# A change to a kernel

A Trainium2 kernel in raw Bass. Each change is traced through the code before it is run; then its result is given, and at the end why.

## The inputs

From the reference program:

~~~python
D_MODEL = 1024
BATCH = 1
SEQ = 1024
DEPTH = 1
DEC_BATCH = 1
DEC_SEQ = 512
PAST_LEN = 128
D_MIX = D_MODEL
D_RWKV = D_MIX // 2
RWKV_HEAD = 64
RWKV_HEADS = D_RWKV // RWKV_HEAD
D_HGRN = D_MIX - D_RWKV
HGRN_HEAD = 128
HGRN_HEADS = D_HGRN // HGRN_HEAD
DECAY_LORA = 64
AAA_LORA = 64
GATE_LORA = 128
HGRN_CHUNK = 32
N_GROUPS = 4
EXPERTS_PER_GROUP = 8
N_EXPERTS = N_GROUPS * EXPERTS_PER_GROUP
TOP_K_IN_GROUP = 2
D_EXPERT = 512
MOE_BLOCK = 128
NORM_EPS = 1e-6
HGRN_NORM_EPS = 1e-5
LNX_EPS = RWKV_HEAD * 1e-5
C_R = 0
C_K = C_R + D_RWKV
C_V = C_K + D_RWKV
C_WD = C_V + D_RWKV
C_AD = C_WD + 2 * DECAY_LORA
C_GD = C_AD + 2 * AAA_LORA
C_RWKV_END = C_GD + GATE_LORA
C_Q = C_RWKV_END
C_F = C_Q + D_HGRN
C_I = C_F + 2 * D_HGRN
C_G = C_I + D_HGRN
D_IN = C_G + D_HGRN
kernel_name = "hymba_rwkv7_hgrn2_hmoe_encoder"
~~~

The reference program's inputs, by name, type and shape:

~~~text
x_prompt: float32 [1, 1024, 1024]
x_sample: float32 [1, 512, 1024]
norm1_w: float32 [1, 1024]
w_in: float32 [1, 1024, 4480]
mu_shift: float32 [1, 1920]
rwkv_w0: float32 [1, 2, 512]
rwkv_w2: float32 [1, 2, 64, 512]
rwkv_a0: float32 [1, 2, 512]
rwkv_a2: float32 [1, 2, 64, 512]
rwkv_g2: float32 [1, 128, 512]
rwkv_k_k: float32 [1, 512]
rwkv_k_a: float32 [1, 512]
rwkv_r_k: float32 [1, 8, 64]
rwkv_lnx_w: float32 [1, 512]
rwkv_lnx_b: float32 [1, 512]
hgrn_lb: float32 [2, 2, 512]
hgrn_gnorm_w: float32 [1, 128]
w_out: float32 [1, 1024, 1024]
norm2_w: float32 [1, 1024]
router_group_w: float32 [1, 1024, 4]
router_group_b: float32 [1, 4]
router_expert_w: float32 [1, 1024, 32]
router_expert_b: float32 [1, 32]
moe_w_gate: float32 [1, 32, 1024, 512]
moe_w_up: float32 [1, 32, 1024, 512]
moe_w_down: float32 [1, 32, 512, 1024]
final_norm_w: float32 [1024]
~~~

## The kernel

This version passes the check below. Parts that the changes do not touch are left out, as marked.

~~~python
from contextlib import ExitStack
import numpy as np
import concourse.bass as bass
from concourse import mybir
F32 = mybir.dt.float32
I32 = mybir.dt.int32
U32 = mybir.dt.uint32
ALU = mybir.AluOpType
ACT = mybir.ActivationFunctionType
AX_X = mybir.AxisListType.X
P = 128
D = 1024
KT = D // P
SEQ_P, SEQ_S = 1024, 512
T = SEQ_P + SEQ_S
SPAN = 512
SPANS = T // SPAN
TILES = T // P
# ... lines 19 to 21 left out
RH = 64
PAIRS = DR // P
# ... lines 24 to 48 left out
    last = SEQ_P // CH - 1
    return last - c if c <= last else last + CHUNKS - c
WAY = (slice(None), slice(None, None, -1))
class Marks:
    def __init__(self, sem, names, base=0):
        self.sem, self.names, self.base, self.k = sem, names.split(), base, 0
    def inc(self, name):
        assert self.names[self.k] == name, (self.names[self.k], name)
        self.k = (self.k + 1) % len(self.names)
        return self.sem, 1
    def ago(self, name, step, back):
        return None if isinstance(step, int) and step < back else self.at(name, step - back)
    def at(self, name, step):
        return self.sem, step * len(self.names) + (self.base + self.names.index(name) + 1)
# ... lines 63 to 73 left out
class Kernel:
# ... lines 75 to 78 left out
    def sem(self, name):
        handle = self.nc.alloc_semaphore(name)
        self.spent.append(handle)
        return handle
# ... lines 83 to 89 left out
            self.ident = sb("ident", [P, P])
            self.headsum = sb("headsum", [P, P])
# ... lines 92 to 148 left out
    def waits(self, eng, *waits):
        for w in waits:
            if w is not None:
                eng.wait_ge(*w)
    def hold_sp(self, sp, *waits):
        self.waits(sp, *waits)
    def hold_pe(self, pe, *waits):
        self.waits(pe, *waits)
# ... lines 157 to 165 left out
    def constants(self):
        nc = self.nc
        made = self.sem("const_made")
        with nc.Block() as block:
            @block.gpsimd
            def _(pool):
                nc.gpsimd.memset(self.ident[:], 0.0).then_inc(made, 1)
                nc.gpsimd.memset(self.headsum[:], 1.0).then_inc(made, 1)
# ... lines 174 to 177 left out
                nc.gpsimd.affine_select(out=self.headsum[:, 0:RH], in_=self.headsum[:, 0:RH], compare_op=ALU.is_gt,
                                        fill=0.0, base=RH, pattern=[[0, RH]], channel_multiplier=-1).then_inc(made, 1)
                nc.gpsimd.affine_select(out=self.headsum[:, RH:], in_=self.headsum[:, RH:], compare_op=ALU.is_ge,
                                        fill=0.0, base=-RH, pattern=[[0, RH]], channel_multiplier=1).then_inc(made, 1)
                pool.wait_ge(made, 6)
    def norm_in(self):
        nc = self.nc
        RING = 4
        with ExitStack() as ctx:
# ... lines 187 to 189 left out
            ss, rs = (sb("n_" + n, [P, TILES]) for n in ("ss", "rs"))
# ... lines 191 to 195 left out
            act_r = Marks(self.sem("n_act_scaled"), "root scaled")
            dve = Marks(self.sem("n_dve_inverse"), "meansq inverse")
            dve_t = Marks(self.sem("n_dve_turned"), "turned")
# ... lines 199 to 202 left out
            with nc.Block() as block:
                @block.sync
                def _(sp):
                    def load(t):
                        self.waits(sp, act_r.ago("scaled", t, RING))
# ... lines 208 to 216 left out
                def _(eng):
                    def squares(t):
                        self.waits(eng, (x_loaded[t % RING], (t // RING + 1) * 16), act_q.ago("squares", t, 1))
# ... lines 220 to 222 left out
                    for t in range(TILES):
# ... lines 224 to 226 left out
                        nc.scalar.activation(rs[:, t:t + 1], rs[:, t:t + 1], ACT.Sqrt).then_inc(*act_r.inc("root"))
                        self.waits(eng, dve.at("inverse", t), pe.ago("transposed", t, RING))
# ... lines 229 to 231 left out
                def _(eng):
                    eng.wait_ge(w_loaded, 16)
                    def turned(t):
                        self.waits(eng, pe.at("transposed", t))
                        nc.vector.tensor_tensor(self.hT[:, :, t * P:(t + 1) * P],
                                                pt[t % 2][:].rearrange("p (c k) -> p c k", c=KT),
                                                w[:].unsqueeze(2).broadcast_to((P, KT, P)),
                                                ALU.mult).then_inc(*dve_t.inc("turned"))
                    for t in range(TILES):
# ... lines 241 to 243 left out
                        self.waits(eng, act_r.at("root", t))
                        nc.vector.reciprocal(rs[:, t:t + 1], rs[:, t:t + 1]).then_inc(*dve.inc("inverse"))
# ... lines 246 to 249 left out
                def _(eng):
                    for t in range(TILES):
                        self.waits(eng, act_r.at("scaled", t), dve_t.ago("turned", t, 2))
                        for c in range(KT):
                            last = nc.tensor.transpose(pt[t % 2][:, c * P:(c + 1) * P],
                                                       xs[t % RING][:, c * P:(c + 1) * P], self.ident[:])
# ... lines 256 to 261 left out
    def project_rwkv(self):
# ... lines 263 to 265 left out
        at = [s * SPAN if s < SEQ_P // SPAN else s * SPAN + 2 for s in range(SPANS)]
        W = T + 2
        with ExitStack() as ctx:
            sb = lambda n, s, dt=F32: ctx.enter_context(nc.sbuf_tensor(n, s, dt))
            psum = lambda n: ctx.enter_context(nc.psum_tensor(n, [P, SPAN], F32))
            wcol = self.r_wcol
            raw = [sb(f"r_raw{q}", [P, PAD]) for q in range(3)]
            mixed = [[sb(f"r_mix{u}{q}", [P, W]) for q in range(3)] for u in range(2)]
            nbr = sb("r_nbr", [P, W])
            tanh_w, low_a, sig_g = (sb(n, [P, W]) for n in ("r_tanhw", "r_lowa", "r_sigg"))
# ... lines 276 to 281 stand in the diff
            e_in, e_out, e_prev = (sb(n, [P, SPAN]) for n in ("r_e_in", "r_e_out", "r_e_prev"))
            ksum = sb("r_ksum", [P, SPAN])
# ... lines 284 to 290 left out
            k_k, k_a, oka, r_k = (sb(n, [P, PAIRS]) for n in ("r_kkw", "r_kaw", "r_oka", "r_rk"))
            pp = [psum(f"r_pp{s}") for s in range(3)]
            pl = [psum(f"r_pl{s}") for s in range(2)]
            pg, pv, pn = psum("r_pg"), psum("r_pv"), psum("r_pn")
# ... lines 295 to 300 left out
            stored = {n: self.sem("r_stored_" + n) for n in ("kb0", "kb1", "ar0", "ar1", "dc", "g", "v", "b")}
            pe_proj = Marks(self.sem("r_pe_proj"), "p0 p1 p2 p3 p4 p5 p6 p7 p8")
# ... lines 303 to 311 stand in the diff
            pool_aux = Marks(self.sem("r_pool_aux"), "gx0 gx1 b0 b1")
# ... lines 313 to 318 stand in the diff
            def col(g, q):
                return 12 + q if g == 0 else (g - 1) + (1, 2, 0)[q] * PAIRS
            with nc.Block() as block:
                @block.sync
                def _(sp):
                    with nc.allow_non_contiguous_dma(reason="small weights, channel-major"):
                        for dst, src in ((mu[:], a["mu_shift"][0].rearrange("(t p) -> p t", p=P)),
                                         (k_k[:], a["rwkv_k_k"][0].rearrange("(t p) -> p t", p=P)),
# ... lines 327 to 383 left out
                    for j in range(PAIRS):
                        for s in range(SPANS):
# ... lines 386 to 394 left out
                    for u in range(2):
                        sp.wait_ge(hg_stored[u], 16 * GATED * SPANS // 2)
# ... lines 397 to 399 left out
                def _(eng):
                    def proj(g, q):
                        for s in range(SPANS):
                            k = 3 * q + s
                            waits = [(w_loaded[q], g * 16 + 16)] if s == 0 else []
                            if k >= 3:
                                waits.append(act_ev.at(f"e{k - 3}", g))
                            elif g:
                                waits.append(act_ev.at(f"e{k + 6}", g - 1))
                            if waits:
                                self.hold_pe(eng, *waits)
                            for c in range(KT):
# ... lines 412 to 425 stand in the diff
                        if s == 0:
                            self.hold_pe(eng, (low_loaded[u], (j - u) * 24 + 48))
                        for d in range(2):
                            r = slice(64 * d, 64 * d + 64)
                            self.hold_pe(eng, act_aux.at("sg0", n) if d else act_aux.at("sg1", n - 1) if n else
# ... lines 431 to 433 left out
                            if n or d:
                                self.hold_pe(eng, act_aux.at("a0", n) if d else act_aux.at("a1", n - 1))
                            nc.tensor.matmul(pl[1][:], low[u][1][r, :], low_a[r, t], start=True, stop=True
                                             ).then_inc(*pe_aux.inc(f"A{d}"))
                        if n:
                            self.hold_pe(eng, dve_aux.at("bonus", n - 1), act_aux.at("v", n - 1))
                        nc.tensor.matmul(pg[:], low[u][2][:], sig_g[:, t], start=True, stop=True
                                         ).then_inc(*pe_aux.inc("G"))
                        if s == 0:
                            self.hold_pe(eng, dve_mix.at("mixed1", j + 1))
                        for i in range(SPAN // P):
                            last = nc.tensor.transpose(pv[:, i * P:(i + 1) * P],
                                                       mixed[1 - u][1][:, at[s] + i * P:at[s] + (i + 1) * P],
                                                       self.ident[:])
                        last.then_inc(*pe_aux.inc("V"))
                    def aux_b(j, s):
                        n = 3 * j + s
                        self.hold_pe(eng, dve_aux.at("kr", n), act_aux.at("g", n))
                        nc.tensor.matmul(pg[:], self.headsum[:], ksum[:], start=True, stop=True
                                         ).then_inc(*pe_aux.inc("BONUS"))
                    def gates(s):
                        for h in range(GATED):
                            m = GATED * s + h
                            self.hold_pe(eng, (w_loaded[h], (GROUPS + 1) * 16),
# ... lines 458 to 460 left out
                                                        start=c == 0, stop=c == KT - 1)
                            last.then_inc(*pe_gate.inc("gate"))
# ... lines 463 to 482 stand in the diff
                        for s in range(SPANS):
                            k = 3 * q + s
                            eng.wait_ge(*pe_proj.at(f"p{k}", g))
                            if s == 0 and g:
# ... lines 487 to 505 stand in the diff
                            self.waits(eng, pe_gate.at("gate", m), (hg_stored[m % 2], m // 2 * 16),
                                       dve_mix.at("mixed2", PAIRS))
                            nc.scalar.activation(hst[m % 2], pp[m % 3][:], ACT.Silu).then_inc(*act_gate.inc("gate"))
                    def aux(j, s, zero):
                        n = 3 * j + s
                        for d in range(2):
                            eng.wait_ge(*pe_aux.at(f"W{d}", n))
                            if not zero:
                                eng.wait_ge(*pool_aux.at(f"gx{d}", n - 1))
                            nc.scalar.activation(sg[d][:], pl[0][:], ACT.Sigmoid, bias=w0[:, d, j:j + 1]
                                                 ).then_inc(*act_aux.inc(f"sg{d}"))
                            eng.wait_ge(*pe_aux.at(f"A{d}", n))
                            if not zero:
                                eng.wait_ge(*pool_aux.at(f"b{d}", n - 1))
# ... lines 520 to 531 stand in the diff
                                eng.wait_ge(*dve_aux.at("R0", n))
                            elif not zero:
                                eng.wait_ge(*dve_aux.at("B1", n - 1))
                            nc.scalar.activation(e_in[:], gi[d][:], ACT.Exp, scale=-DECAY
# ... lines 536 to 538 left out
                            nc.scalar.activation(e_out[:], gi[d][:], ACT.Exp, scale=DECAY
                                                 ).then_inc(*act_aux.inc(f"out{d}"))
                            eng.wait_ge(*pool_aux.at(f"gx{d}", n))
                            nc.scalar.activation(e_prev[:], gx[d][:], ACT.Exp, scale=-DECAY
                                                 ).then_inc(*act_aux.inc(f"prev{d}"))
                            if d == 0:
                                eng.wait_ge(stored["dc"], n * 16 * 2)
# ... lines 546 to 551 stand in the diff
                    for q in range(3):
                        evac(0, q)
# ... lines 554 to 563 stand in the diff
                            if j + 2 <= PAIRS:
# ... lines 565 to 573 stand in the diff
                    pool.wait_ge(cleared, 1)
                    nc.gpsimd.memset(restart[:].rearrange("p (c k) -> p c k", k=CH)[:, :, 0:1], 0.0).then_inc(cleared, 1)
                    for q in range(3):
                        nc.gpsimd.memset(raw[q][:], 0.0).then_inc(cleared, 1)
                    def aux(j, s, zero):
                        n = 3 * j + s
                        for d in range(2):
                            pool.wait_ge(*dve_aux.at(f"scan{d}", n))
                            if not zero:
                                pool.wait_ge(*act_aux.at(f"prev{d}", n - 1))
# ... lines 584 to 591 stand in the diff
                            nc.gpsimd.tensor_tensor(bv[d][:], kk[:, s * SPAN:(s + 1) * SPAN], av[d][:], ALU.mult
                                                    ).then_inc(*pool_aux.inc(f"b{d}"))
                    for j in range(PAIRS):
                        for s in range(SPANS):
                            aux(j, s, 3 * j + s == 0)
                @block.vector
                def _(eng):
# ... lines 599 to 604 left out
                    def mix(g, q, u):
                        eng.wait_ge(*act_ev.at(f"e{3 * q + 2}", g))
                        c = slice(col(g, q), col(g, q) + 1)
                        nc.vector.tensor_scalar(mixed[u][q][:], raw[q][:, 1:1 + W], omu[:, c], None, ALU.mult
                                                ).then_inc(*dve_mix.inc(f"keep{q}"))
                        if q:
                            eng.wait_ge(*dve_mix.at(f"mixed{q - 1}", g))
                        elif not (isinstance(g, int) and g == 0):
                            eng.wait_ge(*dve_mix.at("mixed2", g - 1))
                        nc.vector.tensor_tensor(nbr[:], raw[q][:, 0:W], raw[q][:, 2:2 + W], ALU.add
                                                ).then_inc(*dve_mix.inc(f"nbr{q}"))
# ... lines 616 to 635 stand in the diff
                        c = slice(j, j + 1)
                        mk, mv, mr = (mixed[u][q][:, m] for q in range(3))
                        split = lambda ap: ap.rearrange("p (c k) -> p c k", k=CH)
                        b_at = (slice(0, CH), slice(CH, 2 * CH))
                        k_at = b_at[::-1]
                        for d in range(2):
                            eng.wait_ge(*act_aux.at(f"sg{d}", n))
                            if not zero:
                                eng.wait_ge(*act_aux.at(f"dc{d}", n - 1))
# ... lines 645 to 650 stand in the diff
                                                    ).then_inc(*dve_aux.inc(f"kf{d}"))
                            eng.wait_ge(*dve_aux.at(f"kf{d}", n))
# ... lines 653 to 655 left out
                            eng.wait_ge(*pe_aux.at("BONUS", n - 1))
                        nc.vector.tensor_tensor(ksum[:], kd[0][:], kd[1][:], ALU.add).then_inc(*dve_aux.inc("ksum"))
# ... lines 658 to 663 stand in the diff
                            nc.vector.tensor_tensor(arst[d][:, WAY[d], CH:], split(mr), split(e_in[:]), ALU.mult
                                                    ).then_inc(*dve_aux.inc(f"R{d}"))
                            eng.wait_ge(*act_aux.at(f"prev{d}", n))
                            nc.vector.tensor_tensor(arst[d][:, WAY[d], 0:CH], split(kk[:, s * SPAN:(s + 1) * SPAN]),
# ... lines 668 to 671 left out
                            eng.wait_ge(*pool_aux.at(f"b{d}", n))
# ... lines 673 to 675 left out
                        eng.wait_ge(stored["b"], n * 16)
                        nc.vector.tensor_tensor(bst[:], pg[:], mv, ALU.mult).then_inc(*dve_aux.inc("bonus"))
# ... lines 678 to 696 stand in the diff
        G = 2 * PAIRS
        M = G // 2
# ... lines 699 to 703 left out
        UNITS = len(COLS) * SPANS
        RATE = 9
        with ExitStack() as ctx:
            sb = lambda n, s, dt=F32: ctx.enter_context(nc.sbuf_tensor(n, s, dt))
            psum = lambda n, s: ctx.enter_context(nc.psum_tensor("m_ps_" + n, s, F32))
            kb = [sb(f"m_kb{u}", [P, G, 2 * CH]) for u in range(2)]
            ar = [sb(f"m_ar{u}", [P, G, P]) for u in range(RING)]
            vz = [sb(f"m_v{u}", [P, G, RH]) for u in range(2)]
            sm = [sb(f"m_sm{u}", [P, G, 2 * CH]) for u in range(RING)]
            kbt = [sb(f"m_kbt{u}", [P, G, RH]) for u in range(RING)]
# ... lines 714 to 717 left out
            rs = sb("m_rs", [P, PAIRS, RH])
            state = [sb(f"m_state{u}", [P, G, RH]) for u in range(2)]
            grown = sb("m_grown", [P, G, RH])
# ... lines 721 to 794 left out
            with nc.Block() as block:
# ... lines 796 to 814 left out
                def _(sp):
# ... lines 816 to 818 left out
                    def load_w(k):
                        if k >= 3:
                            self.waits(sp, pe_h.at("unit", place(k - 3, SPANS - 1)))
                        sp.dma_start(wcol[k % 3][:], a_in["w_in"][0, :, TILE_OF(k):TILE_OF(k) + P].rearrange(
                            "(k p) n -> p k n", p=P)).then_inc(w_loaded[k % 3], 16)
                    def load_kb(c):
                        self.waits(sp, pe_s.ago("S", c, 2))
                        sp.dma_start(kb[c % 2][:], kbv[:, :, c:c + 1].rearrange("p g o n -> p g (o n)")
                                     ).then_inc(kb_loaded[c % 2], 16)
                    def load_ar(c):
                        self.waits(sp, pe_c.ago("UO", c, RING))
                        sp.dma_start(ar[c % RING][:, :, 0:2 * CH], arv[:, :, c:c + 1].rearrange("p g o n -> p g (o n)")
                                     ).then_inc(ar_loaded[c % RING], 16)
                    def load_v(c):
                        self.waits(sp, pe_c.ago("MO", c, 2))
# ... lines 834 to 906 left out
                def _(eng):
# ... lines 908 to 952 left out
                    def right(c):
                        self.waits(eng, dve_c.ago("state", c, 1), act_c.ago("O", c, 1),
# ... lines 955 to 1020 left out
                def _(eng):
# ... lines 1022 to 1028 left out
                    def unit(k, s, turned):
                        h, q = COLS[k]
                        self.waits(eng, pe_h.at("unit", place(k, s, turned)))
                        src = pp[(SPANS * k + s) % 2][:]
                        if q == 0:
                            nc.scalar.activation(iraw[s][:], src, ACT.Copy).then_inc(*act_h.inc("unit"))
                        elif turned:
                            self.waits(eng, (v_stored[s % 2], 16 * 5 * (h * (2 - s % 2) + s // 2)))
                            nc.scalar.activation(vst[s % 2][:], src, ACT.Copy).then_inc(*act_h.inc("unit"))
# ... lines 1038 to 1047 left out
                    def logs(m):
                        h, d = m // 2, m % 2
                        for s in range(SPANS):
                            self.waits(eng, dve_k.at(f"k{s}", m))
                            nc.scalar.activation(fl[m % 2][:, span(s)], fl[m % 2][:, span(s)], ACT.Ln,
                                                 scale=olb[:, d, h:h + 1], bias=lb[:, d, h:h + 1]
                                                 ).then_inc(*act_ln.inc(f"ln{s}"))
                    def exps(m, s):
# ... lines 1056 to 1059 left out
                        nc.scalar.activation(kqst[u][:, 0, WAY[d]], rel, ACT.Exp, scale=-1.0).then_inc(*act_e.inc(f"ek{s}"))
# ... lines 1061 to 1063 left out
                    for c, has_a, has_b, has_c in steps():
# ... lines 1065 to 1100 left out
                        if has_c:
                            self.waits(eng, dve_c.at("grown", c), (out_stored, 16 * G * (c // 4 - 1)) if c >= 8 else None)
                            nc.scalar.activation(by_way(oacc[c // 4 % 2])[:, :, :, c % 4 * CH:(c % 4 + 1) * CH], ps_o,
                                                 ACT.Copy).then_inc(*act_c.inc("O"))
# ... lines 1105 to 1107 left out
                def _(eng):
                    for u in range(RING):
                        for h in range(2):
                            r = slice(RH * h, RH * h + RH)
                            nc.vector.tensor_copy(ar[u][r, :, 2 * CH:], self.ident[r, r].unsqueeze(1).broadcast_to(
                                (RH, G, RH))).then_inc(cleared, 1)
# ... lines 1114 to 1227 left out
    def routing_tiles(self, sb):
        NT = 2
# ... lines 1230 to 1237 left out
        self.gmax, self.gmin, self.gsum, self.pg, self.inv, self.m1, self.m2, self.diff, self.e2, self.lowest = (
            sb("q_" + n, [P, NT]) for n in ("gmax", "gmin", "gsum", "pg", "inv", "m1", "m2", "diff", "e2", "lowest"))
# ... lines 1240 to 1244 left out
        self.before = [sb(f"q_before{u}", [P, NT, NE]) for u in range(2)]
# ... lines 1246 to 1254 left out
    def choose(self, eng, g, part):
# ... lines 1256 to 1260 left out
        wide = lambda ap, n: ap.unsqueeze(2).broadcast_to((P, NT, n))
# ... lines 1262 to 1264 left out
        if part == 0:
# ... lines 1266 to 1268 left out
            v.tensor_tensor(self.gd[:], groups, wide(self.gmax[:], NG), ALU.subtract).then_inc(*dve.inc("gd"))
            v.tensor_tensor(self.gcand[:], groups, wide(self.gmax[:], NG), ALU.is_equal).then_inc(*dve.inc("geq"))
# ... lines 1271 to 1276 left out
            v.tensor_tensor(self.goh[:], self.gcand[:], wide(self.gmin[:], NG), ALU.is_equal).then_inc(*dve.inc("goh"))
# ... lines 1278 to 1281 left out
        elif part == 1:
            after("elg")
            for k, (val, top) in enumerate(((self.elg, self.m1), (self.rest, self.m2))):
                v.tensor_reduce(top[:], val[:], AX_X, ALU.max).then_inc(*dve.inc(f"m{k + 1}"))
                after(f"m{k + 1}")
                v.tensor_tensor(self.cand[:], val[:], wide(top[:], EG), ALU.is_equal).then_inc(*dve.inc(f"eq{k}"))
# ... lines 1288 to 1325 left out
    def place(self, eng, g, ps, ranked, signal, added):
# ... lines 1327 to 1331 left out
        v.tensor_tensor(self.pos[:], ps[:, 0:NT * NE].rearrange("p (t e) -> p t e", e=NE),
                        self.region[:].unsqueeze(1).broadcast_to((P, NT, NE)), ALU.add).then_inc(*signal)
# ... lines 1334 to 1346 left out
        v.reciprocal(self.pg[:], self.gsum[:]).then_inc(*dve.inc("pg"))
        self.waits(eng, self.act_q.at("e2", g))
        v.tensor_scalar(self.inv[:], self.e2[:], 1.0, None, ALU.add).then_inc(*dve.inc("add"))
        after("add")
        v.reciprocal(self.inv[:], self.inv[:]).then_inc(*dve.inc("inv"))
        after("inv")
        v.tensor_tensor(self.gate[0][:, t], self.pg[:], self.inv[:], ALU.mult).then_inc(*dve.inc("g1"))
# ... lines 1354 to 1362 left out
    def mix_hgrn_project_out(self):
# ... lines 1364 to 1373 left out
        with ExitStack() as ctx:
            sb = lambda n, s, dt=F32: ctx.enter_context(nc.sbuf_tensor(n, s, dt))
            psum = lambda n, s: ctx.enter_context(nc.psum_tensor("o_ps_" + n, s, F32))
# ... lines 1377 to 1394 left out
            sq, wide = ([sb(f"o_{n}{u}", [P, SPAN]) for u in range(2)] for n in ("sq", "wide"))
# ... lines 1396 to 1402 left out
            ss, rq = (sb("o_" + n, [P, TILES]) for n in ("ss", "rq"))
# ... lines 1404 to 1412 left out
            spread = self.sem("g_spread")
# ... lines 1414 to 1426 left out
            act_sq = Marks(self.sem("o_act_sq"), "sq")
            act_root = Marks(self.sem("o_act_root"), "root")
            act_wide = Marks(self.sem("o_act_wide"), "wide")
            dve_inv = Marks(self.sem("o_dve_inv"), "inv")
# ... lines 1431 to 1433 left out
            act_t = Marks(self.sem("o_act_t"), "sq root")
            dve_x = Marks(self.sem("o_dve_x1"), "x1")
            dve_t = Marks(self.sem("o_dve_t"), "meansq inv h2")
# ... lines 1437 to 1453 left out
            def fillers():
# ... lines 1455 to 1461 left out
                def norm(name, n, cost=0.0):
                    if n < TILES:
                        out.append((name, (ITEMS + n,), cost, ready(n)))
# ... lines 1465 to 1544 left out
            with nc.Block() as block:
# ... lines 1546 to 1576 left out
                def _(sp):
                    def load_kq(c):
                        u = c % 2
                        kqv = self.kq.rearrange("d j two p t -> p two (d j) t")
                        self.waits(sp, pe_s.ago("S", c, 2), dve_s.ago("q", c, 2))
# ... lines 1582 to 1587 left out
                    def load_y(k):
# ... lines 1589 to 1591 left out
                        self.waits(sp, pool_sum.ago("sum", k, RING_B))
                        sp.dma_start(y[:, i, span(s)], self.yT[0, i, :, span(s)]).then_inc(y_loaded[u], 16)
                        sp.dma_start(ob[u][:], self.yT[1, i, :, span(slot(1, s))]).then_inc(y_loaded[u], 16)
                    def load_g(k):
# ... lines 1596 to 1598 left out
                        if is_r(k):
                            s, i = k // PAIRS, k % PAIRS
                            self.waits(sp, dve_r.ago("gated", k, RING_G))
# ... lines 1602 to 1657 left out
                def _(eng):
                    eng.wait_ge(cleared, 3)
                    def scores(c):
                        u = c % 2
                        self.waits(eng, (kq_loaded[u], (c // 2 + 1) * 32), dve_s.at("k3", c), dve_m.ago("mask", c, 1))
# ... lines 1663 to 1701 left out
                    def n_ss(k):
                        self.waits(eng, act_sq.at("sq", k), bank_y.free(("ss", k)))
# ... lines 1704 to 1709 left out
                    def n_wide(k):
                        self.waits(eng, act_wide.at("wide", k), bank_x.free(("wide", k)))
# ... lines 1712 to 1715 left out
                    def half(n, h, part):
                        if h == 0 and part == 0:
                            if n == 0:
                                self.waits(eng, (wout_loaded, 16), dve_r.at("gated", ITEMS - 1))
                            self.waits(eng, dve_h.at("gated", n), dve_x.ago("x1", n, 1))
# ... lines 1721 to 1744 left out
                def _(eng):
                    def turn_k(c, d):
                        self.waits(eng, bank_k.full(("t", c, d)), bank_k.full(("kv", c - 1, d)))
                        nc.scalar.activation(kt[d][:], ps_k[:], ACT.Copy).then_inc(bank_k.read, 1)
                    def out(c, d):
                        t, second = goes_to(c, d)
                        if not second:
# ... lines 1752 to 1758 left out
                            nc.scalar.activation(rows, got, ACT.Copy).then_inc(bank_o.read, 1)
                    def n_sq(k):
                        self.waits(eng, bank_y.full(("ss", k - 2)))
                        if is_r(k):
                            self.waits(eng, bank_x.done(("mean", k)))
                            nc.scalar.activation(sq[k % 2][:], y[:, k % PAIRS, span(k // PAIRS)], ACT.Square
                                                 ).then_inc(*act_sq.inc("sq"))
                        else:
                            t = FINISHED[k - ITEMS]
                            self.waits(eng, summed(t))
                            nc.scalar.activation(by_k(sq[k % 2][:]), hgrn(t), ACT.Square).then_inc(*act_sq.inc("sq"))
                    def n_ss(k):
                        r = var[k % 2][:, 0:2 * PAIRS if is_r(k) else PAIRS]
                        self.waits(eng, bank_y.done(("ss", k)))
                        nc.scalar.activation(r, r, ACT.Sqrt).then_inc(*act_root.inc("root"))
                    def n_inv(k):
                        heads = 2 * PAIRS if is_r(k) else PAIRS
                        self.waits(eng, dve_inv.at("inv", k), bank_x.full(("wide", k - 2)))
                        nc.scalar.activation(wide[k % 2][:].rearrange("p (h n) -> p h n", h=heads),
                                             var[k % 2][:, 0:heads].unsqueeze(2).broadcast_to((P, heads, SPAN // heads)),
                                             ACT.Copy).then_inc(*act_wide.inc("wide"))
                    def x1(n):
                        self.waits(eng, dve_x.at("x1", n))
                        nc.scalar.activation(by_k(work[n % RING_X][:]), self.x1_of(FINISHED[n]), ACT.Square,
                                             accum_out=ss[:, n:n + 1]).then_inc(*act_t.inc("sq"))
                    def msq(n):
                        self.waits(eng, dve_t.at("meansq", n))
                        nc.scalar.activation(rq[:, n:n + 1], rq[:, n:n + 1], ACT.Sqrt).then_inc(*act_t.inc("root"))
                    def turn(n, h):
                        self.waits(eng, bank_x.full(("turn", n, h)), bank_y.full(("logits", n - 1)))
                        nc.scalar.activation(h2T[:, h * SPAN:(h + 1) * SPAN], ps_x[:], ACT.Copy).then_inc(bank_x.read, 1)
# ... lines 1790 to 1795 left out
                def _(eng):
# ... lines 1797 to 1804 left out
                    nc.vector.memset(to3[:], 1.0).then_inc(spread, 1)
                    nc.vector.tensor_copy(upto[:, :, :, 0:1], step(0)).then_inc(spread, 1)
                    nc.vector.tensor_copy(to2[:, :, :, 1:2], step(2)).then_inc(spread, 1)
                    nc.vector.tensor_tensor(to2[:, :, :, 0:1], step(1), step(2), ALU.mult).then_inc(spread, 1)
                    eng.wait_ge(spread, 4)
                    nc.vector.tensor_tensor(upto[:, :, :, 1:2], upto[:, :, :, 0:1], step(1), ALU.mult).then_inc(spread, 1)
                    nc.vector.tensor_copy(to3[:, :, :, 2:3], step(3)).then_inc(spread, 1)
                    nc.vector.tensor_tensor(to3[:, :, :, 1:2], step(2), step(3), ALU.mult).then_inc(spread, 1)
# ... lines 1813 to 2015 left out
                    v.tensor_scalar(which[:], which[:], float(NE - 1), None, ALU.min).then_inc(*dve.inc("last"))
# ... lines 2017 to 2034 left out
    def experts(self):
        nc = self.nc
        with ExitStack() as ctx:
            sb = lambda n, s, dt=F32: ctx.enter_context(nc.sbuf_tensor("e_" + n, s, dt))
            psum = lambda n, w: ctx.enter_context(nc.psum_tensor("e_ps_" + n, [P, w], F32))
# ... lines 2040 to 2166 left out
                        nc.vector.tensor_copy(xT[u][:, 512:], ps_t[:, 512:]).then_inc(*dve_x.inc("turned"))
# ... lines 2168 to 2175 left out
    def combine(self):
        nc = self.nc
        EPS = 1e-6
        with ExitStack() as ctx:
            sb = lambda n, s, dt=F32: ctx.enter_context(nc.sbuf_tensor("c_" + n, s, dt))
            AHEAD = 4
# ... lines 2182 to 2185 left out
            ss, rq = sb("ss", [P, TILES]), sb("rq", [P, TILES])
# ... lines 2187 to 2273 left out
~~~

## The check

Each version is built for the chip and then run in the instruction-level simulator with its race detector on. The run must end, and the outputs must be finite and agree with the reference within bounds. A version can fail by a data race, a semaphore race, a deadlock, NaN or inf, wrong values, a read of memory that it has not written, or a refusal by the build. The simulator fills memory that was never written with NaN and refuses most reads of bytes that still belong to an earlier tile.

## Change 1, to the kernel above

~~~diff
--- before.py
+++ after.py
@@ -276,6 +276,7 @@
             low = [[sb(f"r_low{u}{n}", [P, P]) for n in "wag"] for u in range(2)]
             kk = sb("r_kk", [P, T])
             ksq = sb("r_ksq", [P, SPAN])
+            knorm = sb("r_knorm", [P, 2 * SPAN // P])
             restart = sb("r_restart", [P, SPAN])
             sg, av, gi, gx, kd, bv = ([sb(f"r_{n}_{d}", [P, SPAN]) for d in range(2)]
                                       for n in ("sg", "a", "gi", "gx", "kd", "b"))
@@ -303,9 +304,9 @@
             act_ev = Marks(self.sem("r_act_ev"), "e0 e1 e2 e3 e4 e5 e6 e7 e8")
             dve_mix = Marks(self.sem("r_dve_mix"), "keep0 nbr0 mixed0 keep1 nbr1 mixed1 keep2 nbr2 mixed2")
             act_low = self.sem("r_act_low")
-            act_norm = Marks(self.sem("r_act_norm"), "sq0 sq1 sq2 root0 root1 root2")
-            pe_norm = Marks(self.sem("r_pe_norm"), "ss0 ss1 ss2")
-            dve_norm = Marks(self.sem("r_dve_norm"), "max0 max1 max2 inv0 kk0 inv1 kk1 inv2 kk2")
+            act_norm = Marks(self.sem("r_act_norm"), "sq root wide")
+            pe_norm = Marks(self.sem("r_pe_norm"), "ss turned")
+            dve_norm = Marks(self.sem("r_dve_norm"), "max inv kk")
             pe_aux = Marks(self.sem("r_pe_aux"), "W0 A0 W1 A1 G V BONUS")
             act_aux = Marks(self.sem("r_act_aux"),
                             "sg0 a0 sg1 a1 g v in0 out0 prev0 dc0 in1 out1 prev1 dc1")
@@ -313,6 +314,8 @@
             dve_aux = Marks(self.sem("r_dve_aux"),
                             "scan0 scan1 kf0 kd0 kf1 kd1 ksum kr R0 A0 K0 B0 R1 A1 K1 B1 bonus")
             GROUPS = PAIRS + 1
+            NORMS = PAIRS * SPANS
+            AHEAD = 2
             pe_gate = Marks(self.sem("r_pe_gate"), "gate")
             act_gate = Marks(self.sem("r_act_gate"), "gate")
             hg_stored = [self.sem(f"r_hg_stored{u}") for u in range(2)]
@@ -412,14 +415,20 @@
                                 last = nc.tensor.matmul(pp[s][:], wcol[q][:, c], self.hT[:, c, s * SPAN:(s + 1) * SPAN],
                                                         start=c == 0, stop=c == KT - 1)
                             last.then_inc(*pe_proj.inc(f"p{k}"))
-                    def norm(j):
-                        for s in range(SPANS):
-                            waits = [act_norm.at(f"sq{s}", j)]
-                            if s:
-                                waits.append(dve_norm.at(f"max{s - 1}", j))
-                            self.hold_pe(eng, *waits)
-                            nc.tensor.matmul(pn[:], self.headsum[:], ksq[:], start=True, stop=True
-                                             ).then_inc(*pe_norm.inc(f"ss{s}"))
+                    def norm(v):
+                        if v < NORMS:
+                            self.waits(eng, act_norm.at("sq", v), dve_norm.ago("kk", v, 1))
+                            for i in range(SPAN // P):
+                                last = nc.tensor.matmul(pn[:, 2 * i:2 * i + 2], ksq[:, i * P:(i + 1) * P],
+                                                        self.headsum[:, 0:P:RH], start=True, stop=True)
+                            last.then_inc(*pe_norm.inc("ss"))
+                    def spread(v):
+                        if v < NORMS:
+                            self.waits(eng, act_norm.at("wide", v), dve_norm.at("max", v))
+                            for i in range(SPAN // P):
+                                last = nc.tensor.transpose(pn[:, i * P:(i + 1) * P], ksq[:, i * P:(i + 1) * P],
+                                                           self.ident[:])
+                            last.then_inc(*pe_norm.inc("turned"))
                     def aux_a(j, s, u):
                         n = 3 * j + s
                         t = slice(at[s], at[s] + SPAN)
@@ -463,20 +472,24 @@
                     def first():
                         for q in range(3):
                             proj(0, q)
-                        for q in range(3):
-                            proj(1, q)
+                        proj(1, 0)
+                        proj(1, 1)
                         norm(0)
+                        proj(1, 2)
+                        spread(0)
+                        norm(1)
                     first()
                     for j in range(PAIRS):
                         for s in range(SPANS):
+                            n = SPANS * j + s
                             aux_a(j, s, j % 2)
+                            spread(n + 1)
+                            norm(n + AHEAD)
                             if j + 2 <= PAIRS:
                                 proj(j + 2, s)
                             else:
                                 gates(s)
                             aux_b(j, s)
-                        if j + 1 < PAIRS:
-                            norm(j + 1)
                 @block.scalar
                 def _(eng):
                     def evac(g, q):
@@ -487,19 +500,22 @@
                                 eng.wait_ge(*dve_mix.at(f"mixed{q}", g - 1))
                             nc.scalar.activation(raw[q][:, at[s] + 1:at[s] + 1 + SPAN], pp[s][:], ACT.Copy
                                                  ).then_inc(*act_ev.inc(f"e{k}"))
-                    def norm_sq(j, u):
-                        for s in range(SPANS):
-                            if s == 0:
-                                eng.wait_ge(*dve_mix.at("mixed0", j + 1))
-                            else:
-                                eng.wait_ge(*pe_norm.at(f"ss{s - 1}", j))
-                            nc.scalar.activation(ksq[:], mixed[u][0][:, at[s]:at[s] + SPAN], ACT.Square,
-                                                 scale=k_k[:, j:j + 1]).then_inc(*act_norm.inc(f"sq{s}"))
-                    def norm_root(j):
-                        for s in range(SPANS):
-                            eng.wait_ge(*dve_norm.at(f"max{s}", j))
-                            t = slice(s * SPAN, (s + 1) * SPAN)
-                            nc.scalar.activation(kk[:, t], kk[:, t], ACT.Sqrt).then_inc(*act_norm.inc(f"root{s}"))
+                    def norm_sq(v):
+                        if v < NORMS:
+                            j, s = divmod(v, SPANS)
+                            self.waits(eng, dve_mix.at("mixed0", j + 1), pe_norm.ago("turned", v, 1))
+                            nc.scalar.activation(ksq[:], mixed[(j + 1) % 2][0][:, at[s]:at[s] + SPAN], ACT.Square,
+                                                 scale=k_k[:, j:j + 1]).then_inc(*act_norm.inc("sq"))
+                    def norm_root(v):
+                        if v < NORMS:
+                            self.waits(eng, dve_norm.at("max", v))
+                            nc.scalar.activation(knorm[:], knorm[:], ACT.Sqrt).then_inc(*act_norm.inc("root"))
+                    def norm_wide(v):
+                        if v < NORMS:
+                            self.waits(eng, dve_norm.at("inv", v))
+                            nc.scalar.activation(ksq[:].rearrange("p (h k) -> p h k", k=RH),
+                                                 knorm[:].unsqueeze(2).broadcast_to((P, 2 * SPAN // P, RH)), ACT.Copy
+                                                 ).then_inc(*act_norm.inc("wide"))
                     def gates(s):
                         for h in range(GATED):
                             m = GATED * s + h
@@ -520,12 +536,14 @@
                                 eng.wait_ge(*dve_aux.at(f"kf{d}", n - 1))
                             nc.scalar.activation(av[d][:], pl[1][:], ACT.Sigmoid, bias=a0[:, d, j:j + 1]
                                                  ).then_inc(*act_aux.inc(f"a{d}"))
+                        norm_sq(n + AHEAD)
                         eng.wait_ge(*pe_aux.at("G", n))
                         eng.wait_ge(stored["g"], n * 16)
                         nc.scalar.activation(gst[:], pg[:], ACT.Copy).then_inc(*act_aux.inc("g"))
                         eng.wait_ge(*pe_aux.at("V", n))
                         eng.wait_ge(stored["v"], n * 16 * 5)
                         nc.scalar.activation(vst[:], pv[:], ACT.Copy).then_inc(*act_aux.inc("v"))
+                        norm_root(n + AHEAD)
                         for d in range(2):
                             eng.wait_ge(*dve_aux.at(f"scan{d}", n))
                             if d:
@@ -546,6 +564,7 @@
                             edge = gi[d][:].rearrange("p (c k) -> p c k", k=CH)[:, :, (CH - 1, 0)[d]:(CH, 1)[d]]
                             nc.scalar.activation(dcst[:, d, WAY[d]].unsqueeze(2), edge, ACT.Exp, scale=-DECAY
                                                  ).then_inc(*act_aux.inc(f"dc{d}"))
+                        norm_wide(n + AHEAD)
                     eng.wait_ge(params, 16 * 8)
                     eng.wait_ge(cleared, 5)
                     eng.wait_ge(setup, 3)
@@ -554,10 +573,15 @@
                     for q, (dst, f) in enumerate(((tanh_w, ACT.Tanh), (low_a, ACT.Copy), (sig_g, ACT.Sigmoid))):
                         eng.wait_ge(*dve_mix.at(f"mixed{q}", 0))
                         nc.scalar.activation(dst[:], mixed[0][q][:], f).then_inc(act_low, 1)
-                    for q in range(3):
-                        evac(1, q)
-                    norm_sq(0, 1)
+                    evac(1, 0)
+                    evac(1, 1)
+                    norm_sq(0)
                     norm_root(0)
+                    norm_wide(0)
+                    evac(1, 2)
+                    norm_sq(1)
+                    norm_root(1)
+                    norm_wide(1)
                     for j in range(PAIRS):
                         for s in range(SPANS):
                             aux(j, s, 3 * j + s == 0)
@@ -565,9 +589,6 @@
                                 evac(j + 2, s)
                             else:
                                 gates(s)
-                        if j + 1 < PAIRS:
-                            norm_sq(j + 1, j % 2)
-                            norm_root(j + 1)
                 @block.gpsimd
                 def _(pool):
                     nc.gpsimd.memset(restart[:], 1.0).then_inc(cleared, 1)
@@ -584,8 +605,8 @@
                             nc.gpsimd.tensor_tensor(gx[d][:], gi[d][:], sg[d][:], ALU.subtract
                                                     ).then_inc(*pool_aux.inc(f"gx{d}"))
                         for d in range(2):
-                            if d == 0 and s == 0:
-                                pool.wait_ge(*dve_norm.at("kk2", j))
+                            if d == 0:
+                                pool.wait_ge(*dve_norm.at("kk", n))
                             pool.wait_ge(*act_aux.at(f"a{d}", n))
                             if not zero:
                                 pool.wait_ge(*dve_aux.at(f"B{d}", n - 1))
@@ -616,20 +637,22 @@
                         eng.wait_ge(*dve_mix.at(f"nbr{q}", g))
                         nc.vector.scalar_tensor_tensor(mixed[u][q][:], nbr[:], hmu[:, c], mixed[u][q][:], ALU.mult,
                                                        ALU.add).then_inc(*dve_mix.inc(f"mixed{q}"))
-                    def norm_max(j):
-                        for s in range(SPANS):
-                            eng.wait_ge(*pe_norm.at(f"ss{s}", j))
-                            nc.vector.tensor_scalar(kk[:, s * SPAN:(s + 1) * SPAN], pn[:], 1e-24, None, ALU.max
-                                                    ).then_inc(*dve_norm.inc(f"max{s}"))
-                    def norm_kk(j, u):
-                        for s in range(SPANS):
-                            t = slice(s * SPAN, (s + 1) * SPAN)
-                            eng.wait_ge(*act_norm.at(f"root{s}", j))
-                            nc.vector.reciprocal(kk[:, t], kk[:, t]).then_inc(*dve_norm.inc(f"inv{s}"))
-                            eng.wait_ge(*dve_norm.at(f"inv{s}", j))
-                            nc.vector.scalar_tensor_tensor(kk[:, t], mixed[u][0][:, at[s]:at[s] + SPAN],
-                                                           k_k[:, j:j + 1], kk[:, t], ALU.mult, ALU.mult
-                                                           ).then_inc(*dve_norm.inc(f"kk{s}"))
+                    def norm_max(v):
+                        if v < NORMS:
+                            self.waits(eng, pe_norm.at("ss", v), act_norm.ago("wide", v, 1))
+                            nc.vector.tensor_scalar(knorm[:], pn[:, 0:2 * SPAN // P], 1e-24, None, ALU.max
+                                                    ).then_inc(*dve_norm.inc("max"))
+                    def norm_inv(v):
+                        if v < NORMS:
+                            self.waits(eng, act_norm.at("root", v))
+                            nc.vector.reciprocal(knorm[:], knorm[:]).then_inc(*dve_norm.inc("inv"))
+                    def norm_kk(v):
+                        if v < NORMS:
+                            j, s = divmod(v, SPANS)
+                            self.waits(eng, pe_norm.at("turned", v), pool_aux.at("b1", v - SPANS) if v >= SPANS else None)
+                            nc.vector.scalar_tensor_tensor(kk[:, s * SPAN:(s + 1) * SPAN],
+                                                           mixed[(j + 1) % 2][0][:, at[s]:at[s] + SPAN], k_k[:, j:j + 1],
+                                                           pn[:], ALU.mult, ALU.mult).then_inc(*dve_norm.inc("kk"))
                     def aux(j, s, u, zero):
                         n = 3 * j + s
                         m = slice(at[s], at[s] + SPAN)
@@ -645,6 +668,8 @@
                                 eng.wait_ge(*pool_aux.at(f"gx{d}", n - 1))
                             nc.vector.tensor_tensor_scan(gi[d][:, WAY[d]], restart[:], sg[d][:, WAY[d]], 0.0, ALU.mult,
                                                          ALU.add).then_inc(*dve_aux.inc(f"scan{d}"))
+                        norm_kk(n + 1)
+                        norm_max(n + AHEAD)
                         for d in range(2):
                             eng.wait_ge(*act_aux.at(f"a{d}", n))
                             nc.vector.tensor_scalar(kd[d][:], av[d][:], k_a[:, c], oka[:, c], ALU.mult, ALU.add
@@ -658,6 +683,7 @@
                         eng.wait_ge(*dve_aux.at("ksum", n))
                         nc.vector.scalar_tensor_tensor(ksum[:], mr, r_k[:, c], ksum[:], ALU.mult, ALU.mult
                                                        ).then_inc(*dve_aux.inc("kr"))
+                        norm_inv(n + AHEAD)
                         for d in range(2):
                             eng.wait_ge(*act_aux.at(f"in{d}", n))
                             eng.wait_ge(stored[f"ar{d}"], n * 16)
@@ -678,19 +704,19 @@
                     for q in range(3):
                         mix(0, q, 0)
                     eng.wait_ge(act_low, 3)
-                    for q in range(3):
-                        mix(1, q, 1)
+                    mix(1, 0, 1)
+                    mix(1, 1, 1)
                     norm_max(0)
-                    norm_kk(0, 1)
+                    norm_inv(0)
+                    mix(1, 2, 1)
+                    norm_kk(0)
+                    norm_max(1)
+                    norm_inv(1)
                     for j in range(PAIRS):
                         for s in range(SPANS):
                             aux(j, s, (j + 1) % 2, 3 * j + s == 0)
                             if j + 2 <= PAIRS:
                                 mix(j + 2, s, j % 2)
-                        if j + 1 < PAIRS:
-                            eng.wait_ge(*pool_aux.at("b1", 3 * j + 2))
-                            norm_max(j + 1)
-                            norm_kk(j + 1, j % 2)
     def mix_rwkv_project_hgrn(self, spent):
         nc = self.nc
         a_in = self.a
~~~

### Trace

1. Hunks, in order.
- New `knorm` [128, 8] F32; `act_norm`, `pe_norm` and `dve_norm` get per-span cycles "sq root wide", "ss turned", "max inv kk"; NORMS = 4·3 = 12, AHEAD = 2.
- PE: `norm(v)` makes four matmuls into pn columns 0..7; `spread(v)` makes four transposes filling pn[:, 0:512]. `first()` and the loop are reordered.
- ACT: `norm_sq`, `norm_root` (on knorm), `norm_wide` (knorm broadcast into ksq), placed inside `aux`, with a new prologue.
- Pool: b0 waits for `kk` at n, every span.
- DVE: `norm_max`, `norm_inv`, `norm_kk` (reads pn, writes kk) interleaved in `aux`; the `b1` wait at the pair's end is removed.

2. Arithmetic. The matmul computes lhsT.T @ rhs. lhsT is ksq[:, i*128:(i+1)*128] (128 channels × 128 tokens); rhs is `headsum[:, 0:P:RH]`, columns 0 and 64. Column 0 keeps ones where 64−p > 0, column 64 where p−64 ≥ 0. Output [128 tokens, 2] goes to pn[:, 2i:2i+2], so knorm column 2i+h holds head h of token block i. `norm_wide` writes column 2i+h over ksq columns 128i+64h..+63. Transposing block i gives pn[channel, 128i+token] = inverse norm of that channel's head. max, sqrt and reciprocal keep their order, and kk = mixed·k_k·inverse as before. Shapes agree: 8 groups × 64 = 512.

3. Do four `start=True` matmuls in one bank damage each other? The Trainium skill's PSUM page says the flag clears bits across the bank but not data. None accumulates, so columns 0..7 keep their results. `norm_max` reads only 0:8, all written; `norm_kk` reads 512 columns after four transposes wrote them.

4. Operand legality. `norm_kk` has in0 in SBUF, in1 in PSUM and an SBUF pointer scalar: one PSUM tensor input, allowed. `norm_max` has one PSUM input. The ACT copy takes a zero-step SBUF input. The transposes are fp32 from SBUF to PSUM. The strided rhs steps within the partition. No Pool instruction touches PSUM.

5. Mark order, since `inc` asserts names. DVE: max0 inv0 kk0 max1 inv1, then trip n issues kk(n+1), max(n+2), inv(n+2). Trip 0 gives kk1 max2 inv2; trip 9 gives kk10 max11 inv11; trip 10 only kk11; trip 11 nothing. PE: ss0 turned0 ss1, then turned(n+1), ss(n+2). ACT: three of v=0, three of v=1, then sq, root, wide of n+2. All cycles match.

6. Prologue deadlock? PE runs proj(1,0), proj(1,1), ss0. ss0 needs sq0, which needs mixed0 of group 1. ACT has run evac(1,0) and evac(1,1) first, so DVE's mix(1,0) and mix(1,1) finish. max0 → root0 → inv0 → wide0 follow. PE's proj(1,2) needs e3..e5 of group 1, already evacuated. ACT's evac(1,2) gets p6..p8. turned0 needs wide0 and max0; DVE finishes mix(1,2), then kk0. sq1 needs turned0; ss1 needs sq1 and kk0; max1, root1, inv1, wide1 close. No cycle.

7. Loop deadlock, trip n = 4 (j=1, s=1). ACT issues sg and a, then sq6, which waits turned5. PE reaches `spread(5)` after G and V of aux_a(4). G waits bonus 3 and v 3; V follows it in program order; neither needs ACT past sq6. spread(5) needs wide5, made at the end of ACT aux(3). DVE kk5 follows the scans, needing turned5 and b1(2). ss6 needs sq6 and kk5; max6 needs ss6 and wide5. ACT root6 follows g and v and needs max6. DVE reaches inv6 after kr(4), so ACT's closing wide6 is fed. The exponentials' later wait for R0 is served after inv6. sq6 also needs mixed0 of group 3: mix(3,0) ran after DVE aux(3), with evac(3,0) after ACT aux(3).

8. Last pair. In trip 9 v=11 is the final sq; gates(s) replaces proj. ACT aux(9) ends on wide11, fed by inv11, which lies before DVE's wait for BONUS(9). A PE gate waiting on ACT therefore does not block this chain. Lines 458 to 460 are left out, but no new wait needs a later PE item.

9. Hazards on pn. Transposes of v wait `dve_norm.at("max", v)`, so columns 0..7 have been read. ss(v) waits kk(v−1), so DVE has finished the broad read. No other engine touches pn, so PE and DVE never overlap in its bank.

10. Hazards on ksq and knorm. wide(v) overwrites ksq after inv ← root ← max ← ss, so PE has read the squares. sq(v) waits turned(v−1). max(v) overwrites knorm after wide(v−1). The in-place root and inv each follow the other engine's signal.

11. kk across pairs, where the old `b1` wait was removed. norm_kk(v) overwrites span v%3, last read by b0/b1(v−3), and waits `pool_aux.at("b1", v - SPANS)`: v=3 waits b1(0), issued in DVE aux(2). The DVE readers A0/A1(v−3) are covered too: ACT's in0(v−2) waits B1(v−3), and DVE waited in0(v−2). Pool's b0(n) waits kk(n); b1 follows.

12. Does DVE's own A0(n) see kk(n)? For n ≤ 10, ss(n+1) waits kk(n), and PE then produces W0(n+1), which is after A0(n), so that chain does not order it. Correction: norm(n+1) runs in PE trip n−1, before aux_a(n), so W0(n) → sg0(n) → DVE does order it. For n=11 there is no norm(12). There, kk11 is issued in aux(10) ahead of kf0(10), and DVE waits `kf0` at 10. The skill calls VectorE's queue strict FIFO, and says the next op waits for the pipe to empty; it warns that this alone is not visibility, but a completion wait on a later op and many intervening ops stand before A0(11).

13. mixed lifetime. Norms of pair j read mixed[(j+1)%2][0]; the last, kk(3j+2), runs in aux(3j+1). mix(j+3,0) overwrites it after aux(3j+3). ACT's sq read is covered through turned, which kk waited on. mix(2,0) writes the other buffer.

14. Space grows by 32 data bytes per partition; the total is not visible. The aliasing of `hst` is left out; the visible ACT code waits for mixed2 of PAIRS.

15. Weighing: no printed line yields a race, cycle or wrong operand. The riskiest access is norm_kk's early rewrite of a kk span while Pool works through older spans; `pool_aux.at("b1", v - SPANS)` closes it. The kk11 read in step 12 leaves a small doubt, as do the unseen lines. The forecast is that the version passes.

Verdict before the run: it passes the check (chance of passing: 88 in 100).

### Result

The version passed the check.

## Why change 1 passed

A near version deadlocked:

~~~text
DeadlockException: Deadlock detected!
simulate(): machine quiescent with 36 timeline(s) still parked — deadlock:
  core 0 I-1615: parked on SemWait { wait: SyncWait { sync_type: semaphore, id: 134, ant_name: Some("r_pe_norm"), wait_mode: sem_ge_imm, wait_value: Some(4), wait_reg: None }, receive_overhead_ns: 8 }
  core 0 I-2204: parked on SemWait { wait: SyncWait { sync_type: semaphore, id: 139, ant_name: Some("r_dve_aux"), wait_mode: sem_ge_imm, wait_value: Some(1), wait_reg: None }, receive_overhead_ns: 35 }
[cut]
~~~

From that version to this one:

~~~diff
--- before.py
+++ after.py
@@ -525,5 +525,4 @@
                     def aux(j, s, zero):
                         n = 3 * j + s
-                        norm_sq(n + AHEAD)
                         for d in range(2):
                             eng.wait_ge(*pe_aux.at(f"W{d}", n))
@@ -538,4 +537,5 @@
                             nc.scalar.activation(av[d][:], pl[1][:], ACT.Sigmoid, bias=a0[:, d, j:j + 1]
                                                  ).then_inc(*act_aux.inc(f"a{d}"))
+                        norm_sq(n + AHEAD)
                         eng.wait_ge(*pe_aux.at("G", n))
                         eng.wait_ge(stored["g"], n * 16)
~~~

The riskiest spot is the placement of `norm_sq(n + AHEAD)` in ScalarE's `aux`. Through `pe_norm.ago("turned", v, 1)` it waits for `spread(v - 1)`, which TensorE issues only after all of `aux_a(n)`. `aux_a(n)` itself needs ScalarE: its d=1 part is held by `act_aux.at("sg0", n)` and `act_aux.at("a0", n)`.

In the passing version `norm_sq` follows both sigmoid passes, so TensorE can finish `aux_a(n)` and issue `spread(n + 1)`. That needs only `wide` and `max` of n+1, made a trip earlier or in the prologue.

The near version called `norm_sq` first. In trip 0, v=2 waits for "turned" of step 1. With two names per cycle this is 1·2+2 = 4, the `r_pe_norm` value in the message. ScalarE never reached `sg0`, TensorE stuck in `aux_a(0)`, and `spread(1)` was never issued. The park on `r_dve_aux` at 1 is the wait for `scan0` of trip 0, likely Pool's; DVE's scan needs `sg0`. The message names the waits, not the cycle, which is read from the code.

The deciding rule comes from the code: each engine's stream stops at a wait, so the wait must not precede work that its own producer needs.

The trace in hindsight. The forecast was right. Step 7 decided it: at n=4 it put sg and a ahead of sq6, the order that the near version broke, and noted that `spread(5)` comes after `aux_a(4)`. It did not spell out that `aux_a` needs `sg0` and `a0`, so it showed no cycle without saying what the placement prevents. Steps 8 and 14 touched left-out lines. The pass settles, for the simulator, the step 12 doubt over kk11 and the space and `hst` doubts of step 14. Visibility of kk11 on a chip is not run.

To carry over. When a cross-engine chain is interleaved into a loop, take each wait moved or added and check that its producer, in its own engine's program order, needs nothing the waiting engine issues after that wait.
